# A change to a kernel

A Trainium2 kernel in Tile. Each change is traced through the code before it is run; then its result is given, and at the end why.

## The inputs

From the reference program:

~~~python
D_MODEL = 1024
BATCH = 1
SEQ = 512
DEPTH = 1
CHUNK = 64
Q_BLOCK = 128
EPS = 1e-6
FOX_HEADS = 4
FOX_DIM = 128
GDN_HEADS = 4
GDN_DK = 128
GDN_DV = 128
GDN_CONV = 4
SB_HEADS = 4
SB_DIM = 128
MEM_TOKENS = 256
MEM_HEADS = 4
MEM_DIM = 128
D_FF = 2816
FFN_CONV = 3
N_BRANCH = 3
FOX_W = FOX_HEADS * FOX_DIM
GDN_KW = GDN_HEADS * GDN_DK
GDN_VW = GDN_HEADS * GDN_DV
SB_W = SB_HEADS * SB_DIM
MEM_W = MEM_HEADS * MEM_DIM
IN_SPLITS = (
    FOX_W, FOX_W, FOX_W, FOX_HEADS,
    GDN_KW, GDN_KW, GDN_VW, GDN_HEADS, GDN_HEADS, GDN_VW,
    SB_W, SB_W, SB_W,
    N_BRANCH * D_MODEL,
)
N_IN = sum(IN_SPLITS)
kernel_name = "hybrid_fox_gdn_stickbreak_encoder"
~~~

The reference program's inputs, by name, type and shape:

~~~text
x: float32 [1, 512, 1024]
mem: float32 [1, 256, 1024]
norm_mix: float32 [1, 1024]
w_in: float32 [1, 1024, 8204]
fox_fbias: float32 [1, 4]
fox_qnorm: float32 [1, 128]
fox_knorm: float32 [1, 128]
gdn_conv: float32 [1, 4, 1536]
gdn_a_log: float32 [1, 4]
gdn_dt_bias: float32 [1, 4]
gdn_onorm: float32 [1, 128]
gate_bias: float32 [1, 3072]
w_oa: float32 [1, 512, 1024]
w_ob: float32 [1, 512, 1024]
w_oc: float32 [1, 512, 1024]
w_out: float32 [1, 1024, 1024]
norm_xq: float32 [1, 1024]
norm_mem: float32 [1, 1024]
w_mq: float32 [1, 1024, 512]
w_mkv: float32 [1, 1024, 1024]
mq_norm: float32 [1, 128]
mk_norm: float32 [1, 128]
w_mo: float32 [1, 512, 1024]
norm_ffn: float32 [1, 1024]
w_up: float32 [1, 1024, 5632]
ffn_conv: float32 [1, 3, 5632]
ffn_conv_b: float32 [1, 5632]
w_down: float32 [1, 2816, 1024]
~~~

## The kernel

This version passes the check below.

~~~python
import math
from contextlib import ExitStack
import numpy as np
import concourse.bass as bass
import concourse.tile as tile
from concourse import mybir
F32 = mybir.dt.float32
F32R = mybir.dt.float32r
BF16 = mybir.dt.bfloat16
AF = mybir.ActivationFunctionType
ALU = mybir.AluOpType
AX = mybir.AxisListType
P = 128
DB, MB, GB = 3, 3, 2
WB = (3, 2, 2)
DEFERRED = ("gk", "gq")
CROSS = "k0 q0 k1 q1 w0 k2 q2 w1 k3 q3 w2 w3 v"
ORDER = """K Q N V q R k v p0 F0 p1 F1 f0 S0 p2 S1 F2 p3 f1 e s0 S2 F3 z l f2 n0 n1 S3 n2 n3 n4 n5 f3 s1 s2
s3 n6 a0 a1 n7 c0 y0 y1 y2 y3 c1 b0 b1"""
D = 1024
T = 512
KC = D // P
M = 256
DFF = 2816
NF = DFF // P
H = 4
C = 64
EPS = 1e-6
NEG = -1e30
SCALE = P ** -0.5
COLS = {}
_n = 0
for _name, _w in (("norm_mix", 8), ("norm_mem", 8), ("norm_xq", 8), ("norm_ffn", 8),
                  ("fox_q", 1), ("fox_k", 1), ("mq", 1), ("mk", 1), ("onorm", 1),
                  ("gate_bias", 24), ("gdn_conv", 48), ("ffn_conv", 132), ("ffn_conv_b", 44),
                  ("row_bias", 1), ("row_alog", 1), ("row_sign", 1), ("eps", 1)):
    COLS[_name] = _n
    _n += _w
NCOLS = _n
CONST = {}
_n = 0
for _name, _w in (("ident", P), ("tri", P), ("mask_t", P), ("blk", 4), ("blk_low", 4), ("blk_up", 4)):
    CONST[_name] = (_n, _w)
    _n += _w
NCONST = _n
UNITS = {}
_n = 0
for _name, _w in (("gk", 4), ("gq", 4), ("rows", 1), ("gv", 4), ("f", 12), ("s", 12), ("gate0", 8), ("woa", 4),
                  ("gate2", 8), ("woc", 4), ("gz", 4), ("gate1", 8), ("wob", 4),
                  ("wout", 8), ("mq", 4), ("mk", 4), ("mv", 4), ("mo", 4), ("up", 44), ("down", 22)):
    UNITS[_name] = _n
    _n += _w
NUNITS = _n
def build(nc, tc, ctx, x_t, mem_t, w, cols_d, const_d, unit_d, out_t, dbg=None):
    cp = ctx.enter_context(tc.tile_pool(name="cp", bufs=1))
    wp = ctx.enter_context(tc.tile_pool(name="wp", bufs=3))
    sp = ctx.enter_context(tc.tile_pool(name="sp", bufs=2))
    pd = ctx.enter_context(tc.tile_pool(name="pd", bufs=DB, space=bass.MemoryType.PSUM))
    pm = ctx.enter_context(tc.tile_pool(name="pm", bufs=MB, space=bass.MemoryType.PSUM))
    pg = ctx.enter_context(tc.tile_pool(name="pg", bufs=GB, space=bass.MemoryType.PSUM))
    V, S, G, PE = nc.vector, nc.scalar, nc.gpsimd, nc.tensor
    pool = {}
    def tiles_of(which, tag, bufs, shape=(T,)):
        def alloc(name, dt=F32, n=None):
            return pool[which].tile([P, *(shape if n is None else (n,))], dt, tag=tag, name=name, bufs=bufs)
        return alloc
    work = tiles_of("work", "n", 4)
    awork = tiles_of("work", "w", 8)
    vwork = tiles_of("work", "v", 2)
    gwork = tiles_of("gdn", "gw", 7)
    gkeep = tiles_of("gdn", "gk", 18)
    atile = tiles_of("attn", "a", 16)
    hquad = tiles_of("h", "h", 4, (4, T))
    xquad = tiles_of("late", "xr", 2, (4, T))
    ztile = tiles_of("cross", "z", 18)
    nwork = tiles_of("cross", "zn", 12)
    zquad = tiles_of("cross", "zq", 4, (4, T))
    hidden = tiles_of("hidden", "hid", 2 * NF)
    ptile = tiles_of("pair", "p", 13)
    def dense_ps(name):
        return pd.tile([P, T], F32, tag="d", name=name)
    def misc_ps(name):
        return pm.tile([P, T], F32, tag="m", name=name)
    def gdn_ps(name):
        return pg.tile([P, T], F32, tag="g", name=name)
    def dump(name, ap):
        if dbg is not None and name in dbg:
            nc.sync.dma_start(dbg[name], ap)
    def exp_ln_tables():
        tc.keep_in_program_order(S.preload_act_table_set("natural_log_exp_and_others"))
    def in_one_go(after, tiles, func):
        with tc.issue_after(after.ins), tc.high_priority():
            for t in tiles:
                S.activation(t, t, func)
            exp_ln_tables()
    cols = cp.tile([P, NCOLS], F32, tag="cols", name="cols")
    const = cp.tile([P, NCONST], F32, tag="const", name="const")
    def col(name, i=0, lo=0, hi=P):
        return cols[lo:hi, COLS[name] + i:COLS[name] + i + 1]
    def cst(name):
        o, n = CONST[name]
        return const[:, o:o + n]
    eps = col("eps")
    gains = cols[:, COLS["fox_q"]:COLS["onorm"] + 1]
    ident = cst("ident")
    ones = cp.tile([P, P], F32, tag="ones", name="ones")
    ones_r = cp.tile([P, P], F32R, tag="ones_r", name="ones_r")
    units = {}
    def load_unit(u):
        raw = wp.tile([P, 1024], F32, tag="wraw", name=f"wraw{u}", bufs=WB[0])
        nc.sync.dma_start(raw, w[u])
        return raw
    def split_unit(u):
        raw = units.pop(u) if u in units else load_unit(u)
        hi = wp.tile([P, 1024], F32R, tag="whi", name=f"whi{u}", bufs=WB[1])
        lo = wp.tile([P, 1024], F32R, tag="wlo", name=f"wlo{u}", bufs=WB[2])
        S.activation(hi, raw, AF.Copy)
        V.tensor_tensor(lo, raw, hi.bitcast(F32), ALU.subtract)
        return hi, lo
    def split(src, alloc, name):
        hi = alloc(name + "h", F32R)
        lo = alloc(name + "l", F32R)
        S.activation(hi, src, AF.Copy)
        V.tensor_tensor(lo, src, hi.bitcast(F32), ALU.subtract)
        return hi, lo
    def split_scaled(src, hi, lo, g):
        S.activation(hi, src, AF.Copy, scale=g)
        V.scalar_tensor_tensor(lo, src, g, hi.bitcast(F32), ALU.mult, ALU.subtract)
        return hi, lo
    def mm3(ps, unit, blocks, xs, first, last):
        hi, lo = unit
        for i, (b, (xh, xl)) in enumerate(zip(blocks, xs)):
            PE.matmul(ps, hi[:, b], xh, start=first and i == 0, stop=False)
            PE.matmul(ps, hi[:, b], xl, start=False, stop=False)
        for i, (b, (xh, _)) in enumerate(zip(blocks, xs)):
            PE.matmul(ps, lo[:, b], xh, start=False, stop=last and i == len(xs) - 1)
    def block(i, n=P):
        return slice(i * P, i * P + n)
    def project(u, xs, name, n=T):
        ps = dense_ps(name)
        mm3(ps[:, :n], split_unit(u), [block(k) for k in range(KC)], xs, True, True)
        return ps
    def project_tokens(u, xs, name, nt):
        ps = [dense_ps(f"{name}{t}") for t in range(nt)]
        for g in range(4):
            hi, lo = split_unit(u + g)
            for t in range(nt):
                for q in range(2):
                    kc = 2 * g + q
                    s = slice(q * T, q * T + T)
                    b = slice(t * P, t * P + P)
                    xh, xl = xs[kc][0][:, b], xs[kc][1][:, b]
                    PE.matmul(ps[t], xh, hi[:, s], start=kc == 0, stop=False)
                    PE.matmul(ps[t], xh, lo[:, s], start=False, stop=False)
                    PE.matmul(ps[t], xl, hi[:, s], start=False, stop=kc == KC - 1)
        return ps
    def project_heads(u, ys, name, n=4):
        for g in range(n):
            unit = split_unit(u + g)
            for q in range(2):
                ps = dense_ps(f"{name}{2 * g + q}")
                mm3(ps, unit, [block(4 * q + k) for k in range(4)], ys, True, True)
                yield 2 * g + q, ps
    def rsqrt(ps, name, scale, n=T, work=work):
        a = work(name + "a", F32, n)
        b = work(name + "b", F32, n)
        S.activation(a, ps, AF.Ln, bias=eps, scale=scale)
        S.activation(a, a, AF.Exp, scale=-0.5)
        S.activation(b, a, AF.Square, scale=math.sqrt(scale))
        V.scalar_tensor_tensor(b, ps, EPS / scale, b, ALU.add, ALU.mult)
        V.scalar_tensor_tensor(a, b, -3.0, a, ALU.add, ALU.mult)
        return a
    def head_norm(src, name, scale, n=T, work=work, psum=misc_ps, light=False):
        sq = work(name + "s", F32, n)
        S.activation(sq, src, AF.Square)
        ps = psum(name + "p")
        if light:
            PE.matmul(ps[:, :n], ones, sq, start=True, stop=True)
        else:
            hi, lo = split(sq, lambda name, dt: work(name, dt, n), name)
            PE.matmul(ps[:, :n], ones_r, hi, start=True, stop=False)
            PE.matmul(ps[:, :n], ones_r, lo, start=False, stop=True)
        return rsqrt(ps[:, :n], name, scale, n, work)
    def sum_squares(tiles, name, eng, n=T):
        acc = work(name + "0", F32, n)
        S.activation(acc, tiles[0], AF.Square)
        for i, t in enumerate(tiles[1:]):
            sq = work(f"{name}{i + 1}", F32, n)
            S.activation(sq, t, AF.Square)
            eng.tensor_tensor(acc, acc, sq, ALU.add)
        return acc
    def load_mem(name, alloc):
        out = []
        for k in range(4):
            t = alloc(f"{name}{k}")
            nc.sync.dma_start(t, mem_t[:, k])
            out += [t[:, :M], t[:, M:]]
        return out
    def split_mem(tiles, name, alloc):
        out = []
        for k in range(0, KC, 2):
            hi = alloc(f"{name}h{k}", F32R)
            lo = alloc(f"{name}l{k}", F32R)
            for q in range(2):
                s = slice(q * M, q * M + M)
                out.append(split_scaled(tiles[k + q], hi[:, s], lo[:, s], col("norm_mem", k + q)))
        return out
    def open_pool(name, stack):
        pool[name] = stack.enter_context(tc.tile_pool(name=name, bufs=1))
    open_pool("h", ctx)
    open_pool("work", ctx)
    mixing = ExitStack()
    open_pool("attn", mixing)
    open_pool("pair", mixing)
    gdn_stage = ExitStack()
    open_pool("gdn", gdn_stage)
    nc.sync.dma_start(cols, cols_d)
    hs = []
    for k in range(KC):
        t = ptile(f"x{k}")
        nc.sync.dma_start(t, x_t[:, k])
        hs.append(t)
        if k in (0, 2, 5):
            u = UNITS["gk"] + len(units)
            units[u] = load_unit(u)
    nc.sync.dma_start(const, const_d)
    exp_ln_tables()
    V.tensor_scalar(gains, gains, -0.5, None, ALU.mult)
    G.memset(ones, 1.0)
    V.tensor_copy(ones_r, ones)
    xs, acc = [], None
    for k in range(KC):
        sq = work(f"xsq{k}")
        S.activation(sq, hs[k], AF.Square)
        xs.append(split_scaled(hs[k], gkeep(f"xh{k}", F32R), gkeep(f"xl{k}", F32R), col("norm_mix", k)))
        if acc is not None:
            V.tensor_tensor(sq, sq, acc, ALU.add)
        acc = sq
    ps = misc_ps("xps")
    PE.matmul(ps, ones, acc, start=True, stop=True)
    r_x = cp.tile([P, T], F32, tag="rh", name="r_x")
    V.tensor_scalar(r_x, rsqrt(ps, "rx", 1.0 / D), -0.5, None, ALU.mult)
    gl = cp.tile([P, H, 8], F32, tag="gl", name="gl")
    egl = cp.tile([P, H, 8], F32, tag="egl", name="egl")
    ident_b = cp.tile([P, P], BF16, tag="identb", name="identb")
    V.tensor_copy(ident_b, ident)
    mkt = cp.tile([P, P], BF16, tag="mkt", name="mkt")
    V.tensor_copy(mkt, cst("mask_t"))
    mkt2 = mkt[:, None, :].to_broadcast([P, 4, P])
    def v4(t):
        return t.rearrange("p (a b) -> p a b", a=4)
    def normalize():
        for k in range(KC):
            if k % 4 == 0:
                two = hquad(f"hh{k // 4}", F32R), hquad(f"hl{k // 4}", F32R)
            hi, lo = two[0][:, k % 4], two[1][:, k % 4]
            t = hs[k]
            V.scalar_tensor_tensor(t, t, col("norm_mix", k), r_x, ALU.mult, ALU.mult)
            S.activation(hi, t, AF.Copy)
            V.tensor_tensor(lo, t, hi.bitcast(F32), ALU.subtract)
            hs[k] = hi, lo
    conv = {}
    raws = {}
    def project_conv(g):
        raws[g] = []
        for h in range(H):
            u = UNITS[g] + h
            t = atile(f"{g}u{h}")
            if g in DEFERRED:
                V.tensor_tensor(t, project(u, xs, f"{g}{h}"), r_x, ALU.mult)
            else:
                S.activation(t, project(u, hs, f"{g}{h}"), AF.Copy)
            raws[g].append(t)
    def convolve(g, base):
        conv[g] = cs = [ptile(f"{g}{h}") for h in range(H)]
        for h in range(H):
            t, c, w = raws[g][h], conv[g][h], 4 * (base + h)
            last = S.activation(c, t, AF.Copy, scale=col("gdn_conv", w + 3))
            for i in (1, 2, 3):
                V.scalar_tensor_tensor(c[:, i:], t[:, :T - i], col("gdn_conv", w + 3 - i), c[:, i:], ALU.mult, ALU.add)
        in_one_go(last, cs, AF.Silu)
    R = 96
    rh = rl = None
    rc = cp.tile([P, 4, 3, H], F32, tag="rcol", name="rcol")
    ngc = cp.tile([P, 4, H], F32, tag="ngc", name="ngc")
    beta = cp.tile([P, 4, H], F32, tag="beta", name="beta")
    bege = cp.tile([P, 4, H], F32, tag="bege", name="bege")
    tail = cp.tile([P, 4, H], F32, tag="tail", name="tail")
    def scalars():
        nonlocal rh, rl
        ps = dense_ps("rows")
        mm3(ps[:R, :], split_unit(UNITS["rows"]), [block(k, R) for k in range(KC)], hs, True, True)
        u1 = work("rows_u")
        u2 = work("rows_e")
        msk = work("rows_m")
        ncoef = cp.tile([P, 1], F32, tag="ncoef", name="ncoef")
        G.memset(msk[0:32], 1.0)
        G.memset(msk[32:64], 0.0)
        G.memset(msk[64:96], 1.0)
        G.memset(msk[64:96, 0::C], 0.0)
        V.tensor_scalar(u1[:R], ps[:R, :], col("row_bias", 0, 0, R), col("row_sign", 0, 0, R), ALU.add, ALU.mult)
        S.activation(u2[:R], u1[:R], AF.Abs)
        S.activation(u2[:R], u2[:R], AF.Exp, scale=-1.0)
        S.activation(u2[:R], u2[:R], AF.Ln, bias=1.0)
        V.scalar_tensor_tensor(u1[:R], u1[:R], 0.0, u2[:R], ALU.max, ALU.add)
        S.activation(ncoef[:R], col("row_alog", 0, 0, R), AF.Exp)
        V.tensor_scalar(u1[:R], u1[:R], ncoef[:R], -1.0, ALU.mult, ALU.mult)
        rows = work("rows")
        V.tensor_tensor_scan(rows[:R], msk[:R], u1[:R], 0.0, ALU.mult, ALU.add)
        dump("rows", rows[:R])
        rh = cp.tile([P, T], F32R, tag="rh", name="rh")
        rl = cp.tile([P, T], F32R, tag="rl", name="rl")
        S.activation(rh[:R], rows[:R], AF.Copy)
        V.tensor_tensor(rl[:R], rows[:R], rh[:R].bitcast(F32), ALU.subtract)
        ps = misc_ps("rcol")
        for t in range(4):
            PE.transpose(ps[:, t * R:t * R + R], rows[:R, t * P:t * P + P], ident[:R, :R])
        V.tensor_copy(rc, ps[:, :4 * R].rearrange("p (a b c) -> p a b c", a=4, b=3)[:, :, :, :H])
        V.tensor_scalar(ngc, rc[:, :, 2], -1.0, None, ALU.mult)
        S.activation(beta, rc[:, :, 1], AF.Exp)
        V.tensor_tensor(bege, rc[:, :, 1], rc[:, :, 2], ALU.add)
        S.activation(bege, bege, AF.Exp)
    def select(ps, kind, h, stop=True):
        sel = sp.tile([P, P], F32R, tag="sel", name=f"sel_{kind}{h}")
        def unit(r):
            return ident[:R, r:r + 1].to_broadcast([R, P])
        if kind == "-c":
            V.tensor_scalar(sel[:R], unit(h), -1.0, None, ALU.mult)
        else:
            V.tensor_copy(sel[:R], unit(64 + h))
        PE.matmul(ps, sel[:R], rh[:R], start=True, stop=False)
        PE.matmul(ps, sel[:R], rl[:R], start=False, stop=stop)
    def blocks(name):
        return gwork(name).rearrange("p (a b) -> p a b", a=16)
    comp = blocks("comp")
    comp_low = blocks("comp_low")
    G.memset(comp_low, 0.0)
    atts = [gkeep(f"att{i}") for i in range(2)]
    prep = []
    def prep_head(h):
        cq, ck, cv = (conv[g][h] for g in ("gq", "gk", "gv"))
        rk = head_norm(ck, f"gkn{h}", 1.0, work=gwork, psum=gdn_ps, light=True)
        V.scalar_tensor_tensor(ck, ck, -0.5, rk, ALU.mult, ALU.mult)
        rq = head_norm(cq, f"gqn{h}", 1.0, work=gwork, psum=gdn_ps, light=True)
        V.scalar_tensor_tensor(cq, cq, -0.5 * SCALE, rq, ALU.mult, ALU.mult)
        q, k = cq, ck
        pt = gdn_ps(f"pt{h}")
        select(pt, "g", h)
        qg = gkeep(f"qg{h}")
        S.activation(qg, pt, AF.Exp)
        V.tensor_copy(gl[:, h, :], pt[:, C - 1::C])
        PE.matmul(v4(pt), ident_b, mkt2, start=False, stop=True, skip_group_check=True)
        et = gwork(f"et{h}")
        for t in range(4):
            s = slice(t * P, t * P + P)
            S.activation(et[:, s], pt[:, s], AF.Exp, bias=ngc[:, t, h:h + 1])
        S.activation(egl[:, h, :], gl[:, h, :], AF.Exp)
        for f in range(2):
            b = slice(f * C, f * C + C)
            V.tensor_tensor(tail[b, :, h], gl[b, h, f::2], rc[b, :, 2, h], ALU.subtract)
        S.activation(tail[:, :, h], tail[:, :, h], AF.Exp)
        pk = gdn_ps(f"pk{h}")
        pq = gdn_ps(f"pq{h}")
        for t in range(4):
            s = slice(t * P, t * P + P)
            PE.matmul(pk[:, s], k[:, s], k[:, s], start=True, stop=True)
            PE.matmul(pq[:, s], k[:, s], q[:, s], start=True, stop=True)
        hh = slice(4 * h, 4 * h + 4)
        for m in range(4):
            b = slice(m * 32, m * 32 + 32)
            V.tensor_tensor(comp[b, hh, :], v4(pk)[b, :, b], v4(et)[b, :, b], ALU.mult)
            if m % 2 == 0:
                c = slice(m * 32 + 32, m * 32 + 64)
                V.tensor_tensor(comp_low[b, hh, :], v4(pk)[b, :, c], v4(et)[b, :, c], ALU.mult)
        att = atts[h // 2][:, h % 2 * 256:h % 2 * 256 + 256].rearrange("p (a b) -> p a b", a=4)
        for f in range(2):
            b = slice(f * C, f * C + C)
            V.tensor_tensor(att[b], v4(pq)[b, :, b], v4(et)[b, :, b], ALU.mult)
        pkt = gdn_ps(f"pkt{h}")
        pvt = gdn_ps(f"pvt{h}")
        kb = gkeep(f"kb{h}")
        kt = gkeep(f"kt{h}")
        vb = gkeep(f"vb{h}")
        for t in range(4):
            s = slice(t * P, t * P + P)
            PE.transpose(pkt[:, s], k[:, s], ident)
            PE.transpose(pvt[:, s], cv[:, s], ident)
        for dst, src, c in ((kb, pkt, bege), (kt, pkt, tail), (vb, pvt, beta)):
            V.tensor_tensor(v4(dst), v4(src), c[:, :, h:h + 1].to_broadcast([P, 4, P]), ALU.mult)
        V.tensor_tensor(qg, q, qg, ALU.mult)
        prep.append((kb, kt, vb, qg, att))
    inverse = []
    bup = cp.tile([P, 4, H, 4], F32, tag="bup", name="bup")
    def eliminate():
        low = [ptile(f"low{f}").rearrange("p (j i) -> p j i", j=32) for f in range(2)]
        inv = gwork("inv")
        nc.scalar.dma_start(inv, unit_d)
        inv = inv.rearrange("p (i c) -> p i c", i=32)
        for f in range(2):
            s = slice(16 * f, 16 * f + 16)
            V.transpose(low[f].rearrange("p j i -> p i j"),
                        comp[:, :, None, s].to_broadcast([P, 16, 2, 16]).rearrange("p h c i -> p i h c"))
        bl = cp.tile([P, 32], F32, tag="bl", name="bl")
        V.transpose(bl, beta.rearrange("p t h -> p h t")[:, :, :, None].to_broadcast([P, H, 4, 2]))
        for f in range(2):
            V.tensor_tensor(low[f], low[f], bl[:, None, 16 * f:16 * f + 16].to_broadcast([P, 32, 16]), ALU.mult)
        V.tensor_tensor(bup, beta[:, :, :, None].to_broadcast([P, 4, H, 4]),
                        cst("blk_up")[:, None, None, :].to_broadcast([P, 4, H, 4]), ALU.mult)
        for j in range(31):
            n, m = 31 - j, j // 2 + 1
            t = gwork(f"tmp{j}")[:, :n * m].rearrange("p (a b) -> p a b", a=n)
            for f in range(2):
                a, b = max(j + 1, 16 * f), 16 * f + 16
                if a < b:
                    V.tensor_tensor(t[:, a - j - 1:b - j - 1], low[f][:, j, a - 16 * f:, None].to_broadcast([P, b - a, m]),
                                    inv[:, j, None, :m].to_broadcast([P, b - a, m]), ALU.mult)
            V.tensor_tensor(inv[:, j + 1:, :m], inv[:, j + 1:, :m], t, ALU.subtract)
        xcomp = blocks("xcomp")
        ycomp = blocks("ycomp")
        inverse[:] = xcomp, ycomp
        V.transpose(xcomp.rearrange("p h (c e) -> p c h e", e=2), inv.rearrange("p i c -> p c i"))
        V.transpose(ycomp, xcomp)
    def expand(dst, src, blk, h):
        G.tensor_tensor(dst.rearrange("p (t m c) -> p t m c", t=4, m=4),
                        src[:, 4 * h:4 * h + 4, None, :].to_broadcast([P, 4, 4, 32]),
                        cst(blk)[:, None, :, None].to_broadcast([P, 4, 4, 32]), ALU.mult)
    gdn = []
    def last_level():
        xcomp, ycomp = inverse
        bts, ys = [], []
        for h in range(H):
            bts.append(gwork(f"bt{h}"))
            expand(bts[h], comp_low, "blk_low", h)
        ps = gdn_ps("t1p")
        for h in range(H):
            for t in range(4):
                o = (4 * h + t) * 32
                PE.matmul(ps[:, o:o + 32], bts[h][:, t * P:t * P + P], xcomp[:, 4 * h + t], start=True, stop=True)
        for h in range(H):
            ys.append(gwork(f"y{h}"))
            expand(ys[h], ycomp, "blk", h)
            V.tensor_tensor(bts[h].rearrange("p (t m c) -> p t m c", t=4, m=4),
                            ps[:, h * P:h * P + P].rearrange("p (t c) -> p t c", t=4)[:, :, None, :].to_broadcast([P, 4, 4, 32]),
                            bup[:, :, h, :, None].to_broadcast([P, 4, 4, 32]), ALU.mult)
        ps = gdn_ps("yp")
        for h in range(H):
            for t in range(4):
                o = (4 * h + t) * 32
                PE.matmul(ps[:, o:o + 32], bts[h][:, t * P:t * P + P], ycomp[:, 4 * h + t], start=True, stop=True)
        for h in range(H):
            for m in (0, 2):
                b = slice(m * 32, m * 32 + 32)
                S.activation(v4(ys[h])[b, :, m * 32 + 32:m * 32 + 64],
                             ps[b, h * P:h * P + P].rearrange("p (t c) -> p t c", t=4), AF.Copy, scale=-1.0)
        for h in range(H):
            kb, kt, vb, qg, att = prep[h]
            y = ys[h]
            dump(f"y{h}", y)
            pu = gdn_ps(f"pu{h}")
            pw = gdn_ps(f"pw{h}")
            for t in range(4):
                s = slice(t * P, t * P + P)
                PE.matmul(pu[:, s], y[:, s], vb[:, s], start=True, stop=True)
                PE.matmul(pw[:, s], kb[:, s], y[:, s], start=True, stop=True)
            S.activation(vb, pu, AF.Copy)
            S.activation(kb, pw, AF.Copy)
            gdn.append((vb, kb, qg, att, kt))
    st = [None] * H
    def scan(n):
        t, f = divmod(n, 2)
        b = slice(f * C, f * C + C)
        s = slice(t * P, t * P + P)
        cc = slice(n * C, n * C + C)
        sts = gwork(f"st{n}")
        vns = gwork(f"vn{n}")
        for h in range(H):
            u, wt, qg, att, kt = gdn[h]
            ps = gdn_ps(f"sc{n}{h}")
            if n:
                vn = vns[:, h * P:h * P + P]
                PE.matmul(ps[b, :P], wt[:, cc], st[h], start=True, stop=True)
                V.tensor_tensor(vn[b], u[b, s], ps[b, :P], ALU.subtract)
                vnb = vn[b]
                PE.matmul(ps[:, 256:256 + C], st[h], qg[:, cc], start=True, stop=False)
            else:
                vnb = u[b, s]
            PE.matmul(ps[:, 256:256 + C], vnb, att[b, t], start=n == 0, stop=True)
            S.activation(qg[:, cc], ps[:, 256:256 + C], AF.Copy)
            if n < 7:
                PE.matmul(ps[:, P:2 * P], kt[b, s], vnb, start=True, stop=True)
                s2 = sts[:, h * P:h * P + P]
                if n:
                    V.scalar_tensor_tensor(s2, st[h], egl[:, h, n:n + 1], ps[:, P:2 * P], ALU.mult, ALU.add)
                else:
                    V.tensor_copy(s2, ps[:, P:2 * P])
                st[h] = s2
    def qkv_head(u, h, name, norm, alloc):
        out = alloc(h)
        for which in range(2):
            ps = project(u + 3 * h + which, hs, f"{name}{which}{h}")
            t = out[which]
            if norm is None:
                S.activation(t, ps, AF.Copy, scale=1.0 if which else SCALE)
            else:
                S.activation(t, ps, AF.Copy)
                r = head_norm(t, f"{name}n{which}{h}", 1.0 / P)
                V.scalar_tensor_tensor(t, t, col(norm[which]), r, ALU.mult, ALU.mult)
        ps = project(u + 3 * h + 2, hs, f"{name}v{h}")
        t = vwork(f"{name}vt{h}")
        S.activation(t, ps, AF.Copy)
        ps = misc_ps(f"{name}vp{h}")
        for j in range(4):
            s = slice(j * P, j * P + P)
            PE.transpose(ps[:, s], t[:, s], ident)
        S.activation(out[2], ps, AF.Copy)
        return out
    def packed(name, kinds):
        out, half = [], None
        for i, dt in enumerate(kinds):
            a, c = awork(f"{name}{i}0", dt), awork(f"{name}{i}2", dt)
            if half is None or half[0] != dt:
                t = awork(f"{name}{i}1", dt)
                b, half = t[:, :256], (dt, t[:, 256:])
            else:
                b, half = half[1], None
            out.append([a[:, 384:], b, a[:, :384], c])
        return out
    ya = []
    fox = [None] * H
    def fox_head(h):
        fq, fk, fv = fox[h]
        pc = misc_ps(f"fc{h}")
        select(pc, "-c", h)
        dms, pts = packed(f"fd{h}", (F32, F32))
        for i, dm in enumerate(dms):
            S.activation(dm, pc[:, :P * (i + 1)], AF.Identity, bias=rc[:, i, 0, h:h + 1])
            G.affine_select(dm[:, i * P:], dm[:, i * P:], [[-1, P]], ALU.is_ge, NEG, base=0, channel_multiplier=1)
        out = misc_ps(f"fo{h}")
        for i, dm in enumerate(dms):
            n = P * (i + 1)
            q = slice(i * P, i * P + P)
            ps = misc_ps(f"fs{h}{i}")
            PE.matmul(ps[:, :n], fq[:, q], fk[:, :n], start=True, stop=True)
            V.scalar_tensor_tensor(dm, ps[:, :n], SCALE, dm, ALU.mult, ALU.add)
            mx = sp.tile([P, 2], F32, tag="mx", name=f"fm{h}{i}", bufs=4)
            V.tensor_reduce(mx[:, 0:1], dm, AX.X, ALU.max, negate=True)
            S.activation(dm, dm, AF.Exp, bias=mx[:, 0:1], accum_out=mx[:, 1:2])
            V.reciprocal(mx[:, 1:2], mx[:, 1:2])
            V.tensor_scalar(dm, dm, mx[:, 1:2], None, ALU.mult)
            ps = misc_ps(f"fT{h}{i}")
            for j in range(i + 1):
                s = slice(j * P, j * P + P)
                PE.transpose(ps[:, s], dm[:, s], ident)
            pt = pts[i]
            if i % 2:
                S.activation(pt, ps[:, :n], AF.Copy)
            else:
                V.tensor_copy(pt, ps[:, :n])
            for j in range(i + 1):
                PE.matmul(out[:, q], fv[:, j * P:j * P + P], pt[:, j * P:j * P + P], start=j == 0, stop=j == i)
        ya.append(split(out, atile, f"ya{h}"))
    def fox_tiles(h):
        return [atile(f"f{i}{h}") for i in range(3)]
    def fox_qkv(h):
        fox[h] = qkv_head(UNITS["f"], h, "f", ("fox_q", "fox_k"), fox_tiles)
    mixed = []
    def mix(b, wo, ys, halves=(0, 1)):
        for half in halves:
            gate = [ptile(f"gate{b}{half}{i}") for i in range(4)]
            for i in range(4):
                m = 4 * half + i
                ps = project(UNITS[f"gate{b}"] + m, hs, f"g{b}{m}")
                last = S.activation(gate[i], ps, AF.Identity, bias=col("gate_bias", 8 * b + m))
            in_one_go(last, gate, AF.Sigmoid)
            for i, ps in project_heads(UNITS[wo] + 2 * half, ys, f"{wo}{half}", 2):
                m = 4 * half + i
                V.tensor_tensor(gate[i], gate[i], ps, ALU.mult)
                if len(mixed) < KC:
                    mixed.append(gate[i])
                else:
                    V.tensor_tensor(mixed[m], mixed[m], gate[i], ALU.add)
    tri_r = cp.tile([P, 2, P], F32R, tag="tri_r", name="tri_r")
    V.tensor_copy(tri_r[:, 0], cst("tri"))
    V.tensor_scalar(tri_r[:, 1], ones, -1.0, None, ALU.mult)
    yc = []
    stick = [None] * H
    def stick_head(h):
        sq, sk, sv = stick[h]
        e_t, h_t, a_t = (t[::-1] for t in packed(f"s{h}", (F32R, F32R, F32)))
        later = []
        for j in range(3, -1, -1):
            n = T - j * P
            ps = misc_ps(f"sz{h}{j}")[:, :n]
            PE.matmul(ps, sk[:, j * P:j * P + P], sq[:, j * P:], start=True, stop=True)
            e, eh, ef = e_t[j], h_t[j], a_t[j]
            S.activation(ef, ps, AF.Abs)
            S.activation(ef, ef, AF.Exp, scale=-1.0)
            S.activation(ef, ef, AF.Ln, bias=1.0)
            V.scalar_tensor_tensor(ef, ps, 0.0, ef, ALU.max, ALU.add)
            G.affine_select(ef[:, :P], ef[:, :P], [[1, P]], ALU.is_gt, 0.0, base=0, channel_multiplier=-1)
            S.activation(eh, ef, AF.Copy)
            V.tensor_tensor(e, ef, eh.bitcast(F32), ALU.subtract)
            PE.matmul(ps, tri_r[:, 0], eh, start=False, stop=False, skip_group_check=True)
            PE.matmul(ps, tri_r[:, 0], e, start=False, stop=not later, skip_group_check=True)
            for i, (o, lh, ll) in enumerate(later):
                o -= j * P
                PE.matmul(ps[:, o:], tri_r[:, 1], lh, start=False, stop=False, skip_group_check=True)
                PE.matmul(ps[:, o:], tri_r[:, 1], ll, start=False, stop=i == len(later) - 1, skip_group_check=True)
            later.append((j * P, eh, e))
            aj = a_t[j]
            S.activation(aj, ps, AF.Exp)
            G.affine_select(aj[:, :P], aj[:, :P], [[1, P]], ALU.is_gt, 0.0, base=0, channel_multiplier=-1)
        ps = misc_ps(f"so{h}")
        for j in range(4):
            s = slice(j * P, j * P + P)
            PE.matmul(ps[:, j * P:], sv[:, s], a_t[j], start=j == 0, stop=j == 3)
        yc.append(split(ps, atile, f"yc{h}"))
    def stick_tiles(h):
        return [ptile(f"s{i}{h}") for i in range(3)]
    def stick_qkv(h):
        stick[h] = qkv_head(UNITS["s"], h, "s", None, stick_tiles)
    sz, yb = [], []
    def silu_gate():
        sz.extend(atile(f"sz{h}") for h in range(H))
        for h in range(H):
            ps = project(UNITS["gz"] + h, hs, f"gz{h}")
            last = S.activation(sz[h], ps, AF.Copy)
        in_one_go(last, sz, AF.Silu)
    def delta_out(h):
        o = gdn[h][2]
        dump(f"oT{h}", o)
        r = head_norm(o, f"on{h}", 1.0 / P)
        V.tensor_tensor(r, r, sz[h], ALU.mult)
        y = vwork(f"yb{h}")
        V.scalar_tensor_tensor(y, o, col("onorm"), r, ALU.mult, ALU.mult)
        yb.append(split(y, atile, f"yb{h}"))
    for step in ORDER.split():
        step, h = step[0], int(step[1:] or 0)
        {"p": prep_head, "F": fox_qkv, "f": fox_head, "S": stick_qkv, "s": stick_head, "n": scan,
         "e": lambda h: eliminate(), "l": lambda h: last_level(),
         "K": lambda h: project_conv("gk"), "Q": lambda h: project_conv("gq"), "V": lambda h: project_conv("gv"),
         "k": lambda h: convolve("gk", 4), "q": lambda h: convolve("gq", 0), "v": lambda h: convolve("gv", 8),
         "N": lambda h: normalize(), "R": lambda h: scalars(), "z": lambda h: silu_gate(),
         "a": lambda h: mix(0, "woa", ya, (h,)), "c": lambda h: mix(2, "woc", yc, (h,)),
         "y": delta_out, "b": lambda h: mix(1, "wob", yb, (h,))}[step](h)
    gdn_stage.close()
    ms = []
    for m in range(KC):
        dump(f"mixed{m}", mixed[m])
        if m % 4 == 0:
            hi4, lo4 = hquad(f"msh{m}", F32R), hquad(f"msl{m}", F32R)
        hi, lo = hi4[:, m % 4], lo4[:, m % 4]
        S.activation(hi, mixed[m], AF.Copy)
        V.tensor_tensor(lo, mixed[m], hi.bitcast(F32), ALU.subtract)
        ms.append((hi, lo))
    mixing.close()
    open_pool("late", ctx)
    cross = ExitStack()
    open_pool("cross", cross)
    xr = []
    for i in range(2):
        t = xquad(f"xr{i}")
        nc.sync.dma_start(t, x_t[:, 4 * i:4 * i + 4])
        xr += [t[:, m] for m in range(4)]
    mem_sb = load_mem("mem_sb", ztile)
    quad = []
    def residual(ps, x_in, m, name, gain, acc, alloc):
        V.tensor_tensor(x_in, ps, x_in, ALU.add)
        sq = work(f"{name}s{m}")
        S.activation(sq, x_in, AF.Square)
        if acc is not None:
            V.tensor_tensor(sq, sq, acc, ALU.add)
        if m % 4 == 0:
            quad[:] = [alloc(f"{name}h{m}", F32R), alloc(f"{name}l{m}", F32R)]
        return split_scaled(x_in, quad[0][:, m % 4], quad[1][:, m % 4], col(gain, m)), sq
    xs_mem = split_mem(mem_sb, "mem", ztile)
    acc = sum_squares(mem_sb, "memq", V, M)
    ps = misc_ps("memps")
    PE.matmul(ps[:, :M], ones, acc, start=True, stop=True)
    for t in range(2):
        PE.matmul(ps[:, M + t:M + t + 1], acc[:, t * P:t * P + P], ones[:, 0:1], start=True, stop=True)
    r_mem = ztile("r_mem")
    V.tensor_scalar(r_mem[:, :M + 2], rsqrt(ps[:, :M + 2], "rmem", 1.0 / D, M + 2), -0.5, None, ALU.mult)
    acc = None
    xq = []
    for m in range(KC):
        ps = project(UNITS["wout"] + m, ms, f"wo{m}")
        s, acc = residual(ps, xr[m], m, "xq", "norm_xq", acc, zquad)
        dump(f"x2{m}", xr[m])
        xq.append(s)
    x2 = xr
    ps = misc_ps("xqps")
    PE.matmul(ps, ones, acc, start=True, stop=True)
    r_xq = cp.tile([P, T], F32, tag="rh", name="r_xq")
    V.tensor_scalar(r_xq, rsqrt(ps, "rxq", 1.0 / D), -0.5, None, ALU.mult)
    def memory_key(h):
        ps = project(UNITS["mk"] + h, xs_mem, f"mk{h}", M)
        if h % 2 == 0:
            mem_k.append(ztile(f"memk{h}"))
        kn = mem_k[h // 2][:, h % 2 * M:h % 2 * M + M]
        V.tensor_tensor(kn, ps[:, :M], r_mem[:, :M], ALU.mult)
        r = head_norm(kn, f"mkn{h}", 1.0 / P, M, work=nwork, light=True)
        V.scalar_tensor_tensor(kn, kn, col("mk"), r, ALU.mult, ALU.mult)
    def memory_query(h):
        ps = project(UNITS["mq"] + h, xq, f"mq{h}")
        q = ztile(f"mqT{h}")
        V.tensor_tensor(q, ps, r_xq, ALU.mult)
        r = head_norm(q, f"mqn{h}", 1.0 / P, work=nwork, light=True)
        V.scalar_tensor_tensor(q, q, col("mq"), r, ALU.mult, ALU.mult)
        qs.append(q)
    def memory_weights(h):
        halves = []
        k = mem_k[h // 2][:, h % 2 * M:h % 2 * M + M]
        for g in range(2):
            ps = misc_ps(f"msc{h}{g}").rearrange("p (a b) -> p a b", a=2)
            p = nwork(f"mp{h}{g}").rearrange("p (a b) -> p a b", a=2)
            mx = sp.tile([P, 4], F32, tag="mx", name=f"mm{h}{g}", bufs=4)
            for i in range(2):
                PE.matmul(ps[:, i], qs[h][:, (2 * g + i) * P:(2 * g + i) * P + P], k, start=True, stop=True)
            V.tensor_reduce(mx[:, 0:2], ps, AX.X, ALU.max)
            V.tensor_scalar(mx[:, 0:2], mx[:, 0:2], -SCALE, None, ALU.mult)
            for i in range(2):
                S.activation(p[:, i], ps[:, i], AF.Exp, bias=mx[:, i:i + 1], scale=SCALE, accum_out=mx[:, 2 + i:3 + i])
            V.reciprocal(mx[:, 2:4], mx[:, 2:4])
            for i in range(2):
                V.tensor_scalar(p[:, i], p[:, i], mx[:, 2 + i:3 + i], None, ALU.mult)
            ps = gdn_ps(f"mT{h}{g}").rearrange("p (a b) -> p a b", a=2)
            for i in range(2):
                for j in range(2):
                    PE.transpose(ps[:, j, i * P:i * P + P], p[:, i, j * P:j * P + P], ident)
            pt = awork(f"mpt{h}{g}")
            S.activation(pt, ps.rearrange("p a b -> p (a b)"), AF.Copy)
            halves.append(pt)
        pts.append(halves)
    def memory_values():
        for t, ps in enumerate(project_tokens(UNITS["mv"], xs_mem, "mv", 2)):
            v = vwork(f"memv{t}")
            S.activation(v, ps, AF.Copy, scale=r_mem[:, M + t:M + t + 1])
            mem_v.append(v)
    mem_k, mem_v, qs, pts = [], [], [], []
    for step in CROSS.split():
        {"k": memory_key, "q": memory_query, "w": memory_weights, "v": lambda h: memory_values()}[step[0]](int(step[1:] or 0))
    ym = []
    for h in range(H):
        ps = dense_ps(f"mo{h}")
        for g in range(2):
            for j in range(2):
                PE.matmul(ps[:, g * 256:g * 256 + 256], mem_v[j][:, h * P:h * P + P], pts[h][g][:, j * 256:j * 256 + 256],
                          start=j == 0, stop=j == 1)
        ym.append(split(ps, ztile, f"ym{h}"))
    acc = None
    x3, xf = x2, []
    for m, ps in project_heads(UNITS["mo"], ym, "wmo"):
        s, acc = residual(ps, x2[m], m, "xf", "norm_ffn", acc, hquad)
        dump(f"x3{m}", x3[m])
        xf.append(s)
    ps = misc_ps("xfps")
    PE.matmul(ps, ones, acc, start=True, stop=True)
    r_f = cp.tile([P, T], F32, tag="rl", name="r_f")
    V.tensor_scalar(r_f, rsqrt(ps, "rf", 1.0 / D), -0.5, None, ALU.mult)
    cross.close()
    open_pool("hidden", ctx)
    hid = []
    for m in range(NF):
        ab = []
        for z in range(2):
            j = m + NF * z
            ps = project(UNITS["up"] + 2 * m + z, xf, f"up{j}")
            u = awork(f"u{j}")
            V.tensor_tensor(u, ps, r_f, ALU.mult)
            c = awork(f"uc{j}")
            S.activation(c, u, AF.Identity, bias=col("ffn_conv_b", j), scale=col("ffn_conv", 3 * j + 2))
            for s in (1, 2):
                V.scalar_tensor_tensor(c[:, s:], u[:, :T - s], col("ffn_conv", 3 * j + 2 - s), c[:, s:], ALU.mult, ALU.add)
            ab.append(c)
        S.activation(ab[0], ab[0], AF.Silu)
        V.tensor_tensor(ab[1], ab[0], ab[1], ALU.mult)
        hid.append(split(ab[1], hidden, f"hid{m}"))
    unit = None
    for m in range(KC):
        ps = dense_ps(f"dn{m}")
        k = 0
        while k < NF:
            c = m * NF + k
            if c % 8 == 0:
                unit = split_unit(UNITS["down"] + c // 8)
            n = min(8 - c % 8, NF - k)
            mm3(ps, unit, [block(c % 8 + i) for i in range(n)], hid[k:k + n], k == 0, k + n == NF)
            k += n
        o = awork(f"out{m}")
        V.tensor_tensor(o, ps, x3[m], ALU.add)
        nc.sync.dma_start(out_t[m], o)
def constants():
    i = np.arange(P)
    c = np.zeros((P, NCONST), np.float32)
    def put(name, a):
        o = CONST[name][0]
        c[:, o:o + P] = a
    put("ident", np.eye(P))
    put("tri", np.where(i[:, None] >= i[None, :], -1.0, 0.0))
    same = i[:, None] // C == i[None, :] // C
    put("mask_t", np.where(same & (i[None, :] >= i[:, None]), 0.0, NEG))
    o = CONST["blk"][0]
    c[:, o:o + 4] = i[:, None] // 32 == np.arange(4)[None, :]
    o = CONST["blk_low"][0]
    c[:, o:o + 4] = (i[:, None] // 32 + 1 == np.arange(4)[None, :]) & (i[:, None] // 32 % 2 == 0)
    o = CONST["blk_up"][0]
    c[:, o:o + 4] = (i[:, None] // 32 == 1 + np.arange(4)[None, :]) & (i[:, None] // 32 % 2 == 1)
    return c
def unit_columns():
    i = np.arange(P)
    return (np.arange(32)[None, :, None] == 2 * np.arange(16)[None, None, :] + (i % 2)[:, None, None]).reshape(P, T).astype(np.float32)
def layout(inputs):
    f = np.float32
    g = {k: np.asarray(v) for k, v in inputs.items()}
    def tiles(a, n):
        k, m = a.shape
        t = a.reshape(k // P, P, m // P, P).transpose(2, 0, 1, 3).reshape(-1, 8, P, P)
        t = t.transpose(0, 2, 1, 3).reshape(-1, P, 1024)
        assert t.shape[0] == n, t.shape
        return t
    def tokens(a):
        return a.reshape(4, 2, P, 512).transpose(0, 2, 1, 3).reshape(4, P, 1024)
    def by_head(a):
        return tiles(a, 12).reshape(3, H, P, 1024).transpose(1, 0, 2, 3).reshape(12, P, 1024)
    wi = g["w_in"][0]
    w = np.empty((NUNITS, P, 1024), f)
    def put(name, t):
        w[UNITS[name]:UNITS[name] + t.shape[0]] = t
    put("mk", tiles(g["w_mkv"][0][:, :512], 4))
    put("mv", tokens(g["w_mkv"][0][:, 512:]))
    put("gq", tiles(wi[:, 1540:2052], 4))
    put("gk", tiles(wi[:, 2052:2564], 4))
    put("gv", tiles(wi[:, 2564:3076], 4))
    put("gz", tiles(wi[:, 3084:3596], 4))
    put("f", by_head(wi[:, :1536]))
    put("s", by_head(wi[:, 3596:5132]))
    for b in range(3):
        put(f"gate{b}", tiles(wi[:, 5132 + 1024 * b:5132 + 1024 * (b + 1)], 8))
    put("woa", tiles(g["w_oa"][0], 4))
    put("wob", tiles(g["w_ob"][0], 4))
    put("woc", tiles(g["w_oc"][0], 4))
    put("wout", tiles(g["w_out"][0], 8))
    put("mq", tiles(g["w_mq"][0], 4))
    put("mo", tiles(g["w_mo"][0], 4))
    up = tiles(g["w_up"][0], 44)
    put("up", up.reshape(2, NF, P, 1024).transpose(1, 0, 2, 3).reshape(44, P, 1024))
    put("down", tiles(g["w_down"][0], 22))
    ws = np.zeros((P, KC, P), f)
    for r, c in ((0, 1536), (32, 3076), (64, 3080)):
        ws[:, :, r:r + 4] = wi[:, c:c + 4].reshape(KC, P, 4).transpose(1, 0, 2)
    put("rows", ws.reshape(1, P, 1024))
    cols = np.zeros((P, NCOLS), f)
    def pc(name, a):
        a = a.reshape(-1, P).T
        cols[:, COLS[name]:COLS[name] + a.shape[1]] = a
    for n in ("norm_mix", "norm_mem", "norm_xq", "norm_ffn", "gate_bias", "ffn_conv_b"):
        pc(n, g[n][0])
    pc("fox_q", g["fox_qnorm"][0])
    pc("fox_k", g["fox_knorm"][0])
    pc("mq", g["mq_norm"][0])
    pc("mk", g["mk_norm"][0])
    pc("onorm", g["gdn_onorm"][0])
    pc("gdn_conv", g["gdn_conv"][0].reshape(4, 12, P).transpose(1, 0, 2))
    pc("ffn_conv", g["ffn_conv"][0].reshape(3, 44, P).transpose(1, 0, 2))
    o = COLS["row_bias"]
    cols[0:4, o] = g["fox_fbias"][0]
    cols[64:68, o] = g["gdn_dt_bias"][0]
    cols[64:68, COLS["row_alog"]] = g["gdn_a_log"][0]
    o = COLS["row_sign"]
    cols[0:64, o] = -1.0
    cols[64:96, o] = 1.0
    cols[:, COLS["eps"]] = EPS
    x_t = np.ascontiguousarray(g["x"][0].T.reshape(KC, P, T).transpose(1, 0, 2))
    mem_t = np.ascontiguousarray(g["mem"][0].T.reshape(4, 2, P, M).transpose(2, 0, 1, 3).reshape(P, 4, T))
    return {"x_t": x_t, "mem_t": mem_t, "w": w, "cols": cols, "const": constants(), "unit": unit_columns()}
def kernel(**inputs):
    import concourse.bacc as bacc
    from concourse.bass_utils import run_bass_kernel_spmd
    arrays = layout(inputs)
    nc = bacc.Bacc("TRN2", target_bir_lowering=False, num_devices=1)
    args = [nc.dram_tensor(n, a.shape, F32, kind="ExternalInput").ap() for n, a in arrays.items()]
    out = nc.dram_tensor("out", (KC, P, T), F32, kind="ExternalOutput").ap()
    with tile.TileContext(nc, schedule_with_timeline_sim=True) as tc, ExitStack() as ctx:
        build(nc, tc, ctx, *args, out)
    r = run_bass_kernel_spmd(nc, [arrays], core_ids=[0])
    o = np.asarray(r.results[0]["out"]).reshape(D, T)
    return np.ascontiguousarray(o.T)[None]
~~~

## The check

Each version is built for the chip and then run in the instruction-level simulator with its race detector on. The run must end, and the outputs must be finite and agree with the reference within bounds. A version can fail by a data race, a semaphore race, a deadlock, NaN or inf, wrong values, a read of memory that it has not written, or a refusal by the build. The simulator fills memory that was never written with NaN and refuses most reads of bytes that still belong to an earlier tile. Tile gives a tile its slot at its first write; tiles of one tag take their slots in the order in which the code first writes them, while other ready work may be reordered; a deadlock over slots is found when the kernel is built.

## Change 1, to the kernel above

~~~diff
--- before.py
+++ after.py
@@ -13,6 +13,7 @@
 P = 128
 DB, MB, GB = 3, 3, 2
 WB = (3, 2, 2)
+FYP = (6, 12, 11)
 DEFERRED = ("gk", "gq")
 CROSS = "k0 q0 k1 q1 w0 k2 q2 w1 k3 q3 w2 w3 v"
 ORDER = """K Q N V q R k v p0 F0 p1 F1 f0 S0 p2 S1 F2 p3 f1 e s0 S2 F3 z l f2 n0 n1 S3 n2 n3 n4 n5 f3 s1 s2
@@ -69,14 +70,15 @@
     vwork = tiles_of("work", "v", 2)
     gwork = tiles_of("gdn", "gw", 7)
     gkeep = tiles_of("gdn", "gk", 18)
-    atile = tiles_of("attn", "a", 16)
+    ftile = tiles_of("attn", "f", FYP[0])
+    ytile = tiles_of("attn", "y", FYP[1])
     hquad = tiles_of("h", "h", 4, (4, T))
     xquad = tiles_of("late", "xr", 2, (4, T))
     ztile = tiles_of("cross", "z", 18)
     nwork = tiles_of("cross", "zn", 12)
     zquad = tiles_of("cross", "zq", 4, (4, T))
     hidden = tiles_of("hidden", "hid", 2 * NF)
-    ptile = tiles_of("pair", "p", 13)
+    ptile = tiles_of("pair", "p", FYP[2])
     def dense_ps(name):
         return pd.tile([P, T], F32, tag="d", name=name)
     def misc_ps(name):
@@ -265,7 +267,7 @@
         raws[g] = []
         for h in range(H):
             u = UNITS[g] + h
-            t = atile(f"{g}u{h}")
+            t = ytile(f"{g}u{h}")
             if g in DEFERRED:
                 V.tensor_tensor(t, project(u, xs, f"{g}{h}"), r_x, ALU.mult)
             else:
@@ -558,9 +560,9 @@
                 V.tensor_copy(pt, ps[:, :n])
             for j in range(i + 1):
                 PE.matmul(out[:, q], fv[:, j * P:j * P + P], pt[:, j * P:j * P + P], start=j == 0, stop=j == i)
-        ya.append(split(out, atile, f"ya{h}"))
+        ya.append(split(out, ytile, f"ya{h}"))
     def fox_tiles(h):
-        return [atile(f"f{i}{h}") for i in range(3)]
+        return [ftile(f"f{i}{h}") for i in range(3)]
     def fox_qkv(h):
         fox[h] = qkv_head(UNITS["f"], h, "f", ("fox_q", "fox_k"), fox_tiles)
     mixed = []
@@ -614,14 +616,14 @@
         for j in range(4):
             s = slice(j * P, j * P + P)
             PE.matmul(ps[:, j * P:], sv[:, s], a_t[j], start=j == 0, stop=j == 3)
-        yc.append(split(ps, atile, f"yc{h}"))
+        yc.append(split(ps, ytile, f"yc{h}"))
     def stick_tiles(h):
         return [ptile(f"s{i}{h}") for i in range(3)]
     def stick_qkv(h):
         stick[h] = qkv_head(UNITS["s"], h, "s", None, stick_tiles)
     sz, yb = [], []
     def silu_gate():
-        sz.extend(atile(f"sz{h}") for h in range(H))
+        sz.extend(ftile(f"sz{h}") for h in range(H))
         for h in range(H):
             ps = project(UNITS["gz"] + h, hs, f"gz{h}")
             last = S.activation(sz[h], ps, AF.Copy)
@@ -633,7 +635,7 @@
         V.tensor_tensor(r, r, sz[h], ALU.mult)
         y = vwork(f"yb{h}")
         V.scalar_tensor_tensor(y, o, col("onorm"), r, ALU.mult, ALU.mult)
-        yb.append(split(y, atile, f"yb{h}"))
+        yb.append(split(y, ytile, f"yb{h}"))
     for step in ORDER.split():
         step, h = step[0], int(step[1:] or 0)
         {"p": prep_head, "F": fox_qkv, "f": fox_head, "S": stick_qkv, "s": stick_head, "n": scan,
~~~

### Trace

1. Hunks in diff order.
 - `FYP = (6, 12, 11)` is a new module constant.
 - `atile` (tag "a", 16 slots) becomes `ftile` (tag "f", 6) and `ytile` (tag "y", 12). `ptile` (tag "p") goes from 13 slots to 11.
 - `project_conv`: the raw projections go to "y".
 - `fox_head`: the `ya` pairs go to "y". `fox_tiles`: q, k, v of each head go to "f".
 - `stick_head`: the `yc` pairs go to "y".
 - `silu_gate`: the four `sz` tiles go to "f".
 - `delta_out`: the `yb` pairs go to "y".
 - No shape, PSUM tag or semaphore is touched.

2. Space and names. Each of these tiles is 512 x 4 = 2048 bytes per partition. Before: 16 + 13 = 29 slots. After: 6 + 12 + 11 = 29 slots. The sum is unchanged. All uses of `atile` shown in the kernel are replaced: `project_conv`, `ya`, `fox_tiles`, `yc`, `sz`, `yb`. `F32R` is still passed through `alloc(name + "h", F32R)`, and the allocators have the same signature. No operand changes memory, so engine legality is unchanged.

3. Tag "y", 12 slots. K, Q and V write 4 + 4 + 4 = 12 raw tiles, which fit exactly; each is last read by its `convolve`. Then f0, f1, s0, f2, f3 and s1 write 2 each: 12 live (ya0..3 = 8, yc0..1 = 4). s2 writes yc2h as the 13th. Does it wait on something behind it? `ya` is last read by `project_heads` in a0 and a1, written later in ORDER. Those matmuls use dense PSUM and weights and do not read yc2, and "other ready work may be reordered". In the old tag at the same point, 8 ya + 4 sz + 6 yc = 18 exceeded 16, so that version also needed slots released ahead of the yc2 write. While yc2 and yc3 wait, so2 and so3 hold two of three misc slots, and `mix` takes none. Once a1 has read them, the eight ya slots serve yc2, yc3 and the first yb pairs. This tag alone forms no cycle.

4. Tag "f", 6 slots. F0 and F1 fill six; F2 takes the three freed by f0, F3 those freed by f1. z then wants four: sz0..2 wait for f2, sz3 for f3. Both heads are written after z. In `in_one_go` the preload follows the Silus inside `tc.keep_in_program_order(...)`. If that call holds back every later ACT instruction, f2's and f3's activations could not run before sz3 is written, which would close a cycle. The body of that call is not printed, so this stays possible, not established.

5. Tag "p", first part, 11 slots. x0..x7 take 8 and end in `normalize`. Then q, k, v write 12 conv tiles: gq0..3, gk0..3, gv0..3. Eleven fit, and gv3 needs one released. gq0 is last read by `V.tensor_tensor(qg, q, qg, ALU.mult)` and gk0 by the `pkt` transposes in p0; neither reads gv0. So data alone lets one free early. The ACT work of p0 stands behind v's preload in program order, so the unprinted call of step 4 decides here too. Again possible, not established.

6. Tag "p", middle. If gv3 does get its slot: after p2, head 3's conv tiles (3) + S0 (3) + S1 (3) = 9. After p3, 6 remain, and `low` (2) gives 8. S2 adds 3, giving 11 even if s0 has not yet released. S3 follows s0 and `eliminate`. This stretch fits.

7. Tag "p", the mixes. In a0 and a1, `len(mixed) < KC` holds for all eight trips, so `mixed.append(gate[i])` keeps gate00..gate03 and gate010..gate013, eight tiles. They are next added to by c and b, and last read by `S.activation(hi, mixed[m], AF.Copy)` after the whole ORDER loop. Eight slots are therefore held throughout c0, c1, b0 and b1, and three remain.

8. c0, `mix(2, "woc", yc, (0,))`. The loop writes gates by `last = S.activation(gate[i], ps, AF.Identity, ...)`:
 - i = 0: slot 9.
 - i = 1: slot 10.
 - i = 2: slot 11.
 - i = 3: a twelfth is needed and there are 11.
 What can free one? Candidates are the eight mixed tiles and gates 0..2 of this half.

9. Could gate 0 be released early? Its last reader is `V.tensor_tensor(mixed[m], mixed[m], gate[i], ALU.add)`, which needs `V.tensor_tensor(gate[i], gate[i], ps, ALU.mult)`, which needs the Sigmoid. That Sigmoid is traced in `with tc.issue_after(after.ins)`, with `after` = `last` = the i = 3 activation. Both are on ACT, so the block adds an edge from the i = 3 write to each Sigmoid. The Sigmoid of gate 0 waits for the i = 3 write, and the i = 3 write waits for gate 0's release.

10. Could a mixed tile be released early? mixed[0..3] are also needed by b0's adds, and b0's gates are first written after c0's in the same tag. The final split of mixed[m] depends on those adds. mixed[4..7] wait likewise for c1 and b1. So no: every holder of the 11 slots depends on the blocked write. With 13 slots, 8 + 4 = 12 fitted.

11. Does reordering help? Gates of one tag take slots in code order, and the edge in step 9 is explicit, so no schedule lets c0 finish. The cycle does not rest on the unprinted preload call.

12. Weighing. The values, the operands and the space total give no fault. The c0 cycle is certain on every schedule; the convolution and sz cycles of steps 5 and 4 may be met sooner, but are of the same kind. A slot cycle is found while the kernel is being built, before any output exists. The forecast is a deadlock over the "p" slots.

Verdict before the run: it deadlocks (chance of passing: 3 in 100).

### Result

The version deadlocked.

~~~text
DeadlockException: Deadlock detected!
Tile gate203_3776 (needed by I-3904, InstActivation from kernel.py::575) is waiting for a slot of tag 'p' of pool 'pair' (bufs=11); all of that tag's slots are held by gate000_3337, gate001_3338, gate002_3339, gate003_3340, gate010_3542, gate011_3543, gate012_3544, gate013_3545, gate200_3773, gate201_3774, gate202_3775.
Tile woc02_3952 (needed by I-3953, InstMatmult from kernel.py::135) is waiting for a slot of tag 'd' of pool 'pd' (bufs=3); all of that tag's slots are held by g23_3873, woc00_3916, woc01_3931.
Tile whi54_4113 (needed by I-4115, InstActivation from kernel.py::119) is waiting for a slot of tag 'whi' of pool 'wp' (bufs=2); all of that tag's slots are held by whi53_4081, whi58_3948.
Tile wraw59_4211 (needed by I-4212, InstDMACopy from kernel.py::113) is waiting for a slot of tag 'wraw' of pool 'wp' (bufs=3); all of that tag's slots are held by wraw54_4111, wraw55_4143, wraw56_4175.
Tile yb2h_4047 (needed by I-4049, InstActivation from kernel.py::125) is waiting for a slot of tag 'y' of pool 'attn' (bufs=12); all of that tag's slots are held by yb0h_4001, yb0l_4002, yb1h_4024, yb1l_4025, yc0h_2083, yc0l_2084, yc1h_3137, yc1l_3138, yc2h_3218, yc2l_3219, yc3h_3299, yc3l_3300.
If the tiles on a line above must be live at the same time, raise bufs= for their tag or give some of them another tag.
  line 886, in kernel: with tile.TileContext(nc, schedule_with_timeline_sim=True) as tc, ExitStack() as ctx:
~~~

## Trying a fix

Steps 7 to 9 found it: gate203 wants a slot of tag "p" with bufs=11, held by gate000 to gate003, gate010 to gate013 and gate200 to gate202. A repair must supply twelve; taking one from "y" keeps 29 slots and both new tags.

~~~diff
--- before.py
+++ after.py
@@ -14,5 +14,5 @@
 DB, MB, GB = 3, 3, 2
 WB = (3, 2, 2)
-FYP = (6, 12, 11)
+FYP = (6, 11, 12)
 DEFERRED = ("gk", "gq")
 CROSS = "k0 q0 k1 q1 w0 k2 q2 w1 k3 q3 w2 w3 v"
~~~

Eight mixed gates plus four fit in 12, as do the 12 conv tiles. In "y", the last raw tile now waits for a convolve of gq, which needs nothing behind it. yc1l waits for a0 and a1 while so1, so2 and so3 may hold all three misc slots, but mix takes none. yb1l waits for c1, which needs no yb tile. The space total stays. The main risk is an unforeseen wait around these. Chance of passing: 86 in 100.

The patched version passed the check.

The pass confirms that 12 "p" slots and 11 "y" slots build and run to right values; it was not run on a chip. The patch cures the fault and keeps both new tags, with 29 slots over the three tags. It gives up one "y" slot, so a raw tile, `yc1l` and `yb1l` have to wait. "A repair must supply twelve" holds only while all gates stay in "p" and the edge of `in_one_go` makes the four of a group live together; a separate tag for some would be another place.

## Why change 1 failed

The deciding rule comes from the code and from the check's own terms: a tile takes its slot at its first write, in code order within a tag, and `tc.issue_after(after.ins)` puts every Sigmoid of a group behind the group's fourth write. Gates retained for later adds count on top of that group. Before the change, 13 slots covered 8 + 4 = 12.

On a chip. The build stops while the instructions are being ordered, so no program exists and nothing reaches a chip.

The trace in hindsight. Steps 7 to 9 decided it, and step 10 closed the other way out. Step 7 has two slips that change nothing: the code names the first four tiles `gate000` to `gate003`, and the last reader of `mixed[m]` is `V.tensor_tensor(lo, mixed[m], hi.bitcast(F32), ALU.subtract)`, just after the activation that the step quotes.

Steps 4 and 5 rested on the unprinted body of `keep_in_program_order`, and said so. The build got past both places: the message shows no "f" tile waiting, and "p" had already moved on from the convolution tiles to the mix gates. The patched version keeps 6 "f" slots and passes, so step 4's possible cycle does not close there; its 12 "p" slots hold all 12 convolution tiles, which removes the shortage of step 5. Step 3's finding that "y" forms no cycle by itself agrees with the message, where `yc3l`, `yb0h` and `yb1h` already hold slots, and the pass shows that 11 "y" slots suffice too.

To carry over. When a tag's `bufs` is cut, count the tiles retained across later stages plus the whole group that an ordering edge makes live together, here all four gates written before the first Sigmoid.
